# A change to a kernel

A Trainium2 kernel in raw Bass. Each change is traced through the code before it is run; then its result is given, and at the end why.

## The inputs

From the reference program:

~~~python
D_MODEL = 1024
BATCH = 1
SEQ = 512
DEPTH = 1
DEC_BATCH = 8
DEC_SEQ = 1
PAST_LEN = 1024
PAGE_SIZE = 128
MIX_WIDTH = D_MODEL
MLA_WIDTH = D_MODEL // 2
POOL_WIDTH = MIX_WIDTH - MLA_WIDTH
MLA_HEADS = 4
V_HEAD = MLA_WIDTH // MLA_HEADS
QK_NOPE = 128
QK_ROPE = 64
Q_LORA = 384
KV_LORA = 256
MLA_SCALE = (QK_NOPE + QK_ROPE) ** -0.5
Q_BLOCK = 128
POOL_WINDOWS = (2, 4, 8, 16)
POOL_GROUPS = len(POOL_WINDOWS)
POOL_GROUP_W = POOL_WIDTH // POOL_GROUPS
POOL_STATE = max(POOL_WINDOWS) - 1
N_MEM = 256
MEM_HEADS = 4
MEM_HEAD_DIM = D_MODEL // MEM_HEADS
MEM_SCALE = MEM_HEAD_DIM ** -0.5
D_FF = -(-8 * D_MODEL // (3 * 256)) * 256
IN_WIDTH = Q_LORA + KV_LORA + QK_ROPE + POOL_WIDTH
ROPE_THETA = 10000.0
EPS = 1e-6
kernel_name = "hymba_mla_pool_memxattn_step"
~~~

The reference program's inputs, by name, type and shape:

~~~text
x_prompt: float32 [1, 512, 1024]
x_sample: float32 [8, 1, 1024]
mem_prompt: float32 [1, 256, 1024]
cache_kv_latent: float32 [1, 80, 128, 256]
cache_k_rope: float32 [1, 80, 128, 64]
cache_pool: float32 [1, 8, 15, 512]
cache_mem_k: float32 [1, 8, 256, 4, 256]
cache_mem_v: float32 [1, 8, 256, 4, 256]
page_table: int32 [8, 8]
norm_mix: float32 [1, 1024]
w_in: float32 [1, 1024, 1216]
q_norm: float32 [1, 384]
w_uq: float32 [1, 384, 768]
kv_norm: float32 [1, 256]
w_uk: float32 [1, 256, 4, 128]
w_uv: float32 [1, 256, 4, 128]
w_pool: float32 [1, 4, 128, 128]
pool_scale: float32 [1, 512]
w_out: float32 [1, 1024, 1024]
norm_x: float32 [1, 1024]
mem_norm: float32 [1, 1024]
w_xq: float32 [1, 1024, 1024]
w_mk: float32 [1, 1024, 1024]
w_mv: float32 [1, 1024, 1024]
w_xo: float32 [1, 1024, 1024]
norm_ffn: float32 [1, 1024]
w_gate: float32 [1, 1024, 2816]
w_up: float32 [1, 1024, 2816]
w_down: float32 [1, 2816, 1024]
norm_final: float32 [1024]
~~~

## The kernel

This version passes the check below. Parts that the changes do not touch are left out, as marked.

~~~python
from contextlib import ExitStack
import numpy as np
import concourse.bass as bass
from concourse import mybir
F32 = mybir.dt.float32
F32R = mybir.dt.float32r
I32 = mybir.dt.int32
U32 = mybir.dt.uint32
ALU = mybir.AluOpType
ACT = mybir.ActivationFunctionType
AX = mybir.AxisListType.X
P = 128
D = 1024
KD = D // P
TP = 512
NB = 8
T = TP + NB
TH = T // 2
HALF = [(0, TH), (TH, T)]
PROMPT = [(0, TH), (TH, TP)]
NH = 4
QL, KVL, RP, PW = 384, 256, 64, 512
NOPE = 128
QH = NOPE + RP
KQ = QL // P
PAGE, NPG = 128, 8
NPHYS = 80
TPP = PAGE * NPG // P
NMEM = 256
MD = 256
FF = 2816
NF = FF // P
WINDOWS = (2, 4, 8, 16)
NST = 15
EPS = 1e-6
MLA_SCALE = float(QH) ** -0.5
MEM_SCALE = float(MD) ** -0.5
BIG = -3.0e38
G_MIX, G_X, G_FFN, G_FIN, G_MEM, G_PS, G_Q, G_KV = 0, 8, 16, 24, 32, 40, 44, 47
NG = 49
NC_CONST = 3 * P + 2 * T + 4 * 16 + 1 + NB
SQ = 32
RAW, SPL = 2, 3
RING = 7
S_IN = 0
S_UQ = S_IN + 10
S_POOL = S_UQ + 3
S_UV = S_POOL + 1
S_OUT = S_UV + 1
S_MK = S_OUT + KD
S_MV = S_MK + KD
S_XQ = S_MV + KD
S_XO = S_XQ + KD
S_FFN = S_XO + KD
S_DOWN = S_FFN + 2 * NF
DPART = [(0, 8), (8, 16), (16, 22)]
NSLOT = S_DOWN + 3 * KD
class Order:
    def __init__(self, keys):
        self.at = {k: n for n, k in enumerate(keys)}
        assert len(self.at) == len(keys)
    def __getitem__(self, key):
        return self.at[key]
def units():
    return [(h, i) for h in range(NH) for i in range(4)]
def bank_order():
# ... lines 67 to 114 left out
            o += [("cs", h + 1, 0), ("cs", h + 1, 1)]
        o += [("cpt", h, 0), ("cpt", h, 1), ("qb", 2 * h, 0), ("qb", 2 * h, 1)]
        o += [("cpv", h, 0), ("cpv", h, 1), ("qb", 2 * h + 1, 0), ("qb", 2 * h + 1, 1)]
    o += [("cmxt",), ("cmxb",), ("ctot",)]
    o += [("xo", m, f) for m in range(KD) for f in (0, 1)]
    for j in range(NF):
        o += [("g", j, 0), ("g", j, 1), ("u", j, 0), ("u", j, 1)]
        if j == 0:
            o += [("ssq", "nf", f) for f in (0, 1)]
    o += [("d", m, f) for m in range(KD) for f in (0, 1)]
    o += [("ssq", "nz", f) for f in (0, 1)]
    o += [("y", t, k) for t in range(5) for k in (0, 1)]
    return o
def val_order():
    o = [("gT",), ("xs1",)] + [("x1", c) for c in range(KD)] + [("cpT",)]
    for m in range(10):
        if m == 0:
            o += [("ms", "n1", f) for f in (0, 1)]
        if m < 3:
            o += [("cq", m, f) for f in (0, 1)]
        elif m < 5:
            o += [("ckv", m - 3, f) for f in (0, 1)]
        elif m == 5:
            o += [("krx", f) for f in (0, 1)]
        else:
            o += [("up", m - 6, f) for f in (0, 1)]
        if m == 6:
            o += [("kr", f) for f in (0, 1)]
        if m == 7:
            o += [("ms", "nq", f) for f in (0, 1)]
        if m == 8:
            o += [("ms", "nkv", f) for f in (0, 1)]
            o += [("c", r, f) for f in (0, 1) for r in (0, 1)]
    o += [("qn", h, f) for h in range(NH) for f in (0, 1)]
    o += [("qx", p, f) for p in (0, 1) for f in (0, 1)]
    o += [("pm", g) for g in range(4)]
    o += [("qr", p, f) for p in (0, 1) for f in (0, 1)]
    o += [("qls",), ("sprod",)]
    us = units()
    o += [("negm",) + us[0], ("negm",) + us[1], ("pn",) + us[0]]
    for n in range(len(us)):
        o += [("pn",) + v for v in us[n + 1:n + 2]] + [("negm",) + v for v in us[n + 2:n + 3]]
    o += [("turned", b) for b in range(NB)] + [("bias",), ("own_p",), ("spread_p",), ("rows",)]
    for m in range(KD):
        o += [("xo1", m, f) for f in (0, 1)]
        if m == 1:
            o += [("ms", "mem"), ("memn",)]
    o += [("ms", "nx", f) for f in (0, 1)]
    for m in range(KD):
        o += [("xq", m, f) for f in (0, 1)]
    o += [("cnegm", 0)]
    for h in range(NH):
        o += [("cnegm", v) for v in range(h + 1, min(h + 2, NH))] + [("cpn", h)]
    o += [("cmx",), ("cdiag",), ("cdif",), ("csum",), ("cpnorm",)]
    o += [("xo2", m, f) for m in range(KD) for f in (0, 1)]
    o += [("ms", "nf", f) for f in (0, 1)]
    for j in range(NF):
        o += [("gv", j, 0), ("gv", j, 1), ("h", j, 0), ("h", j, 1)]
    o += [("xo3", m, f) for m in range(KD) for f in (0, 1)]
    o += [("ms", "nz", f) for f in (0, 1)]
    o += [("yT", m, f) for f in (0, 1) for m in range(KD)]
    return o
def split_order():
    o = [("x1", c) for c in range(KD)] + [("xs1",)] + [("wuk", h) for h in range(NH)]
    for m in range(10):
        if m < 3:
            o += [("cq", m, f) for f in (0, 1)]
        if m == 6:
            o += [("kr", f) for f in (0, 1)]
        if m == 8:
            o += [("c", r, f) for f in (0, 1) for r in (0, 1)]
    o += [("qn", h, f) for h in range(NH) for f in (0, 1)]
    for g in range(4):
        o += [("pm", g)]
    for g in range(4):
        o += [("py", g, f) for f in (0, 1)]
        if g < 2:
            o += [("qr", g, f) for f in (0, 1)]
    o += [("cn", t) for t in range(4)]
    o += [("ql", 0, 0), ("ql", 0, 1)]
    for h, i in units():
        o += [("pt", h, i)]
        if i == 0 and h + 1 < NH:
            o += [("ql", h + 1, 0), ("ql", h + 1, 1)]
        if i == 0 and h:
            o += [("uv", h - 1)]
        if i == 3:
            o += [("pv", h, 0), ("pv", h, 1)]
    o += [("uv", NH - 1), ("ot",), ("uvs",)]
    for m in range(KD):
        o += [("xo1", m, f) for f in (0, 1)]
        if m == 1:
            o += [("mt", k) for k in range(4)]
    for j in range(16):
        if j < 8:
            o += [("mm", j)]
        if j >= 2 and j % 2 == 0 and j // 2 - 1 >= 4:
            o += [("mn", j // 2 - 1)]
    o += [("mn", 7)]
    o += [("xq", m, f) for m in range(KD) for f in (0, 1)]
    for h in range(NH):
        o += [("cpt", h, 0), ("cpt", h, 1), ("cpv", h, 0), ("cpv", h, 1)]
    o += [("co",)]
    o += [("xo2", m, f) for m in range(KD) for f in (0, 1)]
    o += [("h", j, f) for j in range(NF) for f in (0, 1)]
    return o
ROOTS = ["n1", "nq", "nkv", "mem", "nx", "nf", "nz"]
def in_value(m, f):
    if m < 3:
        return ("cq", m, f)
    if m < 5:
        return ("ckv", m - 3, f)
    return ("krx", f) if m == 5 else ("up", m - 6, f)
BY_LOW = ("ot", "wuk", "py", "ql", "pt", "uv", "pv", "uvs", "mt", "cpt", "cpv")
BY_VALUE = {
    "ssq": lambda norm, f: ("ms", norm, f),
    "gain": lambda: ("gT",), "xs": lambda: ("xs1",), "xt": lambda c: ("x1", c), "cp": lambda: ("cpT",),
    "in": in_value, "un": lambda h, f: ("qn", h, f), "ur": lambda p, f: ("qx", p, f), "qls": lambda: ("qls",),
    "o": lambda m, f: ("xo1", m, f), "xq": lambda m, f: ("xq", m, f), "xo": lambda m, f: ("xo2", m, f),
    "g": lambda j, f: ("gv", j, f), "d": lambda m, f: ("xo3", m, f),
}
def build(nc, a, consts, outs):
    (y_p, y_s, o_kvp, o_krp, o_poolp, o_mk, o_mv, o_kvs, o_krs, o_pools) = outs
    BANK, VAL, SPLIT = Order(bank_order()), Order(val_order()), Order(split_order())
    ctx = ExitStack()
    with ctx:
        base = -(-nc.sbuf_base // 64) * 64
        RB = T * 4
        where = {"at": base}
        def take(n):
            at = where["at"]
            where["at"] = at + -(-n // 32) * 32
            assert where["at"] <= nc.sbuf_usable_end, where["at"]
            return at
        def at(name, shape, dt, offset):
            return nc.alloc_sbuf_tensor_at(name, [P] + shape, dt, offset=offset)
        def keep(name, shape, dt=F32):
            return at(name, shape, dt, take(4 * int(np.prod(shape))))
        xT = keep("xT", [KD, T])
# ... lines 254 to 256 left out
        ident = keep("ident", [P])
# ... lines 258 to 265 left out
        rstd = keep("rstd", [T])
# ... lines 267 to 269 left out
        o_tmp = where["at"]
# ... lines 271 to 282 left out
        b0 = take(16 * RB)
# ... lines 284 to 342 left out
        CB, RPB = TPP * KVL * 4, TPP * RP * 4
# ... lines 344 to 351 left out
        NK = (KVL + RP) // SQ
        q_diag = at("q_diag", [NK, P // SQ, NB, NH], F32, o_wuk)
        S = at("S", [TPP, SQ], F32, o_s)
        own_nat = at("own_nat", [KVL], F32, o_s + 1024)
        PT = at("PT", [TPP, NB, NH], F32, o_s + 2048)
        o_rows = at("o_rows", [KVL], F32, o_wuk + NK * P * 4)
        PS = TPP * SQ + NH
# ... lines 359 to 385 left out
        Pc = at("Pc", [2, 2, 2, NMEM], F32, b0 + K3 * 8192)
        qcs = at("qcs", [KD, NB], F32, take(256))
        where["at"] = a0
        h_hi = keep("h_hi", [NF, T], F32R)
        h_lo = keep("h_lo", [NF, T], F32R)
        gate = keep("gate", [2, TH])
        sig = keep("sig", [2, TH])
        upv = keep("upv", [2, TH])
        hv = keep("hv", [2, TH])
        yT = at("yT", [KD, T], F32, b0)
        y_nat = at("y_nat", [2, D], F32, b0 + KD * RB)
        ps = ctx.enter_context(nc.psum_tensor("ps", [P, 8, 512], F32))
        accO = ps[:, RING]
        def sem(name):
            return ctx.enter_context(nc.semaphore(name))
        bank_full = [sem(f"bank_full{i}") for i in range(RING)]
        bank_free = [sem(f"bank_free{i}") for i in range(RING)]
        w_loaded = [sem(f"w_loaded{i}") for i in range(RAW)]
        w_hi, w_lo = sem("w_hi"), sem("w_lo")
        down_used = sem("down_used")
        val = sem("val")
        hi, lo = sem("hi"), sem("lo")
        root = sem("root")
# ... lines 409 to 420 left out
        past_mixed = sem("past_mixed")
        kv_in = [sem(f"kv_in{i}") for i in range(K3)]
        v_used = sem("v_used")
        mem_sq = sem("mem_sq")
        s_exp, c_exp = sem("s_exp"), sem("c_exp")
        sig_set = sem("sig_set")
        qcs_set = sem("qcs_set")
        stored = sem("stored")
        kv_st = sem("kv_st")
        y_st = [sem(f"y_st{i}") for i in range(2)]
        def gain(row):
            return gT[:, row:row + 1]
        def full(eng, key):
            n = BANK[key]
            eng.wait_ge(bank_full[n % RING], n // RING + 1)
            return ps[:, n % RING]
        own_frees = [0] * RING
        free_count = {}
        for n, key in enumerate(bank_order()):
            if key[0] not in BY_LOW and key[0] not in BY_VALUE:
                own_frees[n % RING] += 1
                free_count[key] = own_frees[n % RING]
        def freed(eng, key):
            if key[0] in BY_LOW:
                eng.wait_ge(lo, SPLIT[key] + 1)
            elif key[0] in BY_VALUE:
                eng.wait_ge(val, VAL[BY_VALUE[key[0]](*key[1:])] + 1)
            else:
                eng.wait_ge(bank_free[BANK[key] % RING], free_count[key])
        def frees(ins, key):
            assert key in free_count
            ins.then_inc(bank_free[BANK[key] % RING], 1)
        w_in, w_uq, w_uv = a["w_in"][0], a["w_uq"][0], a["w_uv"][0]
        def columns(w, c0, k0=0, k1=KD, n=P):
            return w[k0 * P:k1 * P, c0:c0 + n].rearrange("(k p) n -> p k n", p=P)
        slots = []
        def slot(k, n, parts):
            slots.append((k, n, parts))
        in_cols = [0, 128, 256, 384, 512, None, 704, 832, 960, 1088]
        for c0 in in_cols:
# ... lines 461 to 481 left out
        for s, (_, _, parts) in enumerate(slots):
            count[s % RAW] += 16 * len(parts)
            landed.append(count[s % RAW])
        def used(eng, s):
            if s >= S_DOWN:
                m, part = divmod(s - S_DOWN, 3)
                if part == 2:
                    full(eng, ("d", m, 1))
                else:
                    eng.wait_ge(down_used, 2 * m + part + 1)
            elif s >= S_FFN:
                j, i = divmod(s - S_FFN, 2)
# ... lines 494 to 504 left out
                           S_POOL: ("py", 3, 1), S_UV: ("uvs",)}[s])
            else:
                full(eng, ("in", s - S_IN, 1))
        def pieces(s):
            n = slots[s][0] * slots[s][1]
            return [(0, n // 2), (n // 2, n)]
        def w(s, k, c0=0, n=P):
            o = k * slots[s][1] + c0
            return whi[:, s % SPL, o:o + n], wlo[:, s % SPL, o:o + n]
        block = ctx.enter_context(nc.Block())
        @block.sync
        def _(sp):
            def load_w(s):
                if s >= RAW:
                    sp.wait_ge(w_lo, 2 * (s - RAW + 1))
                k, n, parts = slots[s]
                view = wraw[:, s % RAW, 0:k * n].rearrange("p (k n) -> p k n", k=k)
                for c0, width, src in parts:
                    sp.dma_start(view[:, :, c0:c0 + width], src).then_inc(w_loaded[s % RAW], 16)
            c = 0
            for t, n in ((ident, P), (perm, P), (mask, P)):
                sp.dma_start(t[:, :], consts[:, c:c + n]).then_inc(consts_in, 16)
                c += n
            row = 0
            for name, n in (("norm_mix", 8), ("norm_x", 8), ("norm_ffn", 8), ("norm_final", 8), ("mem_norm", 8),
                            ("pool_scale", 4), ("q_norm", 3), ("kv_norm", 2)):
                g = a[name] if name == "norm_final" else a[name][0]
                sp.dma_start(gains[row:row + n, :], g.rearrange("(c p) -> c p", p=P)).then_inc(gains_in, 16)
                row += n
            sp.dma_start(x_nat[0:NB, 4, :], a["x_sample"].rearrange("b t d -> (b t) d")).then_inc(x_in, 16)
            for t in range(4):
                sp.dma_start(x_nat[:, t, :], a["x_prompt"][0, t * P:(t + 1) * P, :]).then_inc(x_in, 16)
            load_w(0)
            load_w(1)
            sp.dma_start(wuk_raw[:, :, :], a["w_uk"][0].rearrange("(k p) h n -> p k (h n)", p=P)).then_inc(wuk_in, 16)
            sp.dma_start(cp_nat[0:NB * NST, :], a["cache_pool"][0].rearrange("b t c -> (b t) c")).then_inc(cp_in, 16)
            sp.dma_start(rope_c[:, :], consts[:, c:c + T]).then_inc(rope_in, 16)
            sp.dma_start(rope_s[:, :], consts[:, c + T:c + 2 * T]).then_inc(rope_in, 16)
            sp.dma_start(small[:, :], consts[:, c + 2 * T:]).then_inc(rope_in, 16)
            for i in range(NPG):
                rows = slice(i * P // NPG, (i + 1) * P // NPG)
                sp.dma_start(page_ids[rows, :], a["page_table"][:, i:i + 1].rearrange("b o -> o b")
                             .to_broadcast([P // NPG, NB]), allow_slow_non_contiguous=True).then_inc(ids_in, 16)
            sp.dma_start(o_pools[0, :, 0:NST - 1, :], a["cache_pool"][0, :, 1:NST, :]).then_inc(stored, 16)
            for s in range(2, S_OUT + 3):
                load_w(s)
            sp.wait_ge(lo, SPLIT["uvs",] + 1)
            for t in range(2):
                sp.dma_start(m_nat[:, t, :], a["mem_prompt"][0, t * P:(t + 1) * P, :]).then_inc(mem_in, 16)
            for s in range(S_OUT + 3, S_XO + 2):
                load_w(s)
            full(sp, ("xq", KD - 1, 1))
            for n in range(2 * NB):
                if K3 <= n < NB + K3:
                    freed(sp, ("qb", n - K3, 1))
                elif n >= K3:
                    sp.wait_ge(v_used, n - K3 - NB + 1)
                src = a["cache_mem_k" if n < NB else "cache_mem_v"][0, n % NB]
                sp.dma_start(kv_ring[:, n % K3, :, :], src.rearrange("(p m) h d -> p m (h d)", m=2)).then_inc(kv_in[n % K3], 16)
            for s in range(S_XO + 2, NSLOT):
                load_w(s)
            sp.wait_ge(stored, 16 * 7)
            sp.wait_ge(kv_st, 32)
            sp.wait_ge(y_st[0], 48)
            sp.wait_ge(y_st[1], 32)
        @block.gpsimd
        def _(gp):
            steps, done = [0], [0]
            def step(ins):
                steps[0] += 1
                ins.then_inc(gp_step, 1)
                gp.wait_ge(gp_step, steps[0])
            gp.memset(ones[:, :], 1.0).then_inc(ones_set, 1)
            gp.wait_ge(ones_set, 1)
            def squares(norm, src, chunks, at_):
                prev = {"n1": None, "nq": "n1", "nkv": "nq", "nx": "nkv", "nf": "nx", "nz": "nf"}[norm]
                for c in range(chunks):
                    for f in (0, 1):
                        if norm == "n1":
                            gp.wait_ge(val, VAL["x1", c] + 1 if f == 0 else VAL["xs1",] + 1)
                        else:
                            gp.wait_ge(val, VAL[src, c, f] + 1)
                        if c == 0 and prev:
                            full(gp, ("ssq", prev, f))
                        c0, c1 = HALF[f]
                        x = at_(c)[:, c0:c1]
                        if c == 0:
                            step(gp.tensor_tensor(acc[:, c0:c1], x, x, ALU.mult))
                        else:
                            step(gp.tensor_tensor(sq[:, :], x, x, ALU.mult))
                            ins = gp.tensor_tensor(acc[:, c0:c1], acc[:, c0:c1], sq[:, :], ALU.add)
                            if c == chunks - 1:
                                ins.then_inc(sums, 1)
                                done[0] += 1
                                gp.wait_ge(sums, done[0])
                            else:
                                step(ins)
# ... lines 602 to 609 left out
            gp.tensor_scalar(row_ids[:, :], page_ids[:, :], float(PAGE // TPP), row_in_page[:, 0:1],
                             ALU.mult, ALU.add).then_inc(rows_known, 1)
            gp.wait_ge(rows_known, 1)
            full(gp, ("in", 9, 1))
# ... lines 614 to 618 left out
            for g in range(4):
                gp.wait_ge(val, VAL["up", g, 1] + 1)
                if g:
                    gp.wait_ge(val, VAL["pm", g - 1] + 1)
                src = up[:, g, :]
                n = NST + T
# ... lines 625 to 636 left out
            for b in range(NB):
# ... lines 638 to 650 left out
                elif b == NB - 1:
                    full(gp, ("uv", NH - 1))
                    gp.wait_ge(val, VAL["turned", 0] + 1)
                for dst, src in ((past_c[b], c_rows), (past_r[b], r_rows)):
                    n = src.shape[1]
                    gp.indirect_dma_start(dst.rearrange("p j r -> p (j r)") , None, src[:, :],
                                          bass.IndirectOffsetOnAxis(row_ids[:, :][:, b:b + 1], 0)).then_inc(c_in[b], 16)
            full(gp, ("sc", NB - 1))
            gp.memset(P_pad[:, :], 0.0).then_inc(pad_set, 1)
            squares("nx", "xo1", KD, lambda c: xT[:, c, :])
            squares("nf", "xo2", KD, lambda c: xT[:, c, :])
            squares("nz", "xo3", KD, lambda c: xT[:, c, :])
        @block.scalar
        def _(act):
            splits = [0]
            def split_w(s):
                if s >= NSLOT:
                    return
                act.wait_ge(w_loaded[s % RAW], landed[s])
                if s >= SPL:
                    used(act, s - SPL)
                for c0, c1 in pieces(s):
                    act.activation(whi[:, s % SPL, c0:c1], wraw[:, s % RAW, c0:c1], ACT.Copy).then_inc(w_hi, 1)
            def high(key, dst, src, scale=1.0):
                assert SPLIT[key] == splits[0], key
                splits[0] += 1
                act.activation(dst, src, ACT.Copy, scale=scale).then_inc(hi, 1)
            def after(key):
                act.wait_ge(val, VAL[key] + 1)
            def stage(key, dst, src):
                frees(act.activation(dst, src, ACT.Copy), key)
            def roots(norm, t):
                after(("ms", norm) if norm == "mem" else ("ms", norm, 1))
                act.activation(t, t, ACT.Sqrt).then_inc(root, 1)
            split_w(0)
            after(("gT",))
# ... lines 687 to 760 left out
            def exps(n):
                h, i = us[n]
                b = full(act, ("s", h, i))
                after(("negm", h, i))
                frees(act.activation(prob[i][:, :], b[:, 0:(i + 1) * P], ACT.Exp, bias=stat[:, 1, i:i + 1],
                                     scale=MLA_SCALE, accum_out=stat[:, 2, i:i + 1]), ("s", h, i))
# ... lines 767 to 836 left out
            def cexps(h):
                after(("cnegm", h))
                for ip in (0, 1):
                    b = full(act, ("cs", h, ip))
                    for i in (0, 1):
                        c = 2 * ip + i
                        ins = act.activation(Pc[:, h % 2, ip, i, :], b[:, i * NMEM:(i + 1) * NMEM], ACT.Exp,
                                             bias=cstat[:, 1, h % 2, c:c + 1], scale=MEM_SCALE,
                                             accum_out=cstat[:, 2, h % 2, c:c + 1])
                    frees(ins, ("cs", h, ip))
# ... lines 847 to 855 left out
            after(("cdif",))
            act.activation(Pcs[:, :, :, :], Dc[:, :, :, :], ACT.Exp, scale=MEM_SCALE).then_inc(c_exp, 1)
            act.wait_ge(v_used, NB)
            high(("co",), A_hi[:, :, TP:T], accO[:, 0:KD * NB].rearrange("p (j b) -> p j b", j=KD))
# ... lines 860 to 866 left out
                split_w(S_FFN + 2 * j + 3)
                if j == 0:
                    roots("nf", rstd[:, :])
                for f, (c0, c1) in enumerate(HALF):
                    after(("gv", j, f))
                    act.activation(sig[:, f, :], gate[:, f, :], ACT.Sigmoid).then_inc(sig_set, 1)
                for f, (c0, c1) in enumerate(HALF):
                    after(("h", j, f))
                    high(("h", j, f), h_hi[:, j, c0:c1], hv[:, f, :])
            for s in range(S_DOWN + 2, NSLOT):
                split_w(s)
            roots("nz", rstd[:, :])
            for t in range(5):
                n = P if t < 4 else NB
                if t >= 2:
                    act.wait_ge(y_st[t % 2], 16 * (t // 2))
                for k in (0, 1):
                    stage(("y", t, k), y_nat[0:n, t % 2, k * 512:(k + 1) * 512], full(act, ("y", t, k))[0:n, :])
                for k in (0, 1):
                    freed(act, ("y", t, k))
                dst = y_p[0, t * P:(t + 1) * P, :] if t < 4 else y_s.rearrange("b t d -> (b t) d")
                act.dma_start(dst, y_nat[0:n, t % 2, :]).then_inc(y_st[t % 2], 16)
            assert splits[0] == len(SPLIT.at)
        @block.vector
        def _(dve):
            steps, splits, vals = [0], [0], [0]
            def step(ins):
                steps[0] += 1
                ins.then_inc(dve_step, 1)
                dve.wait_ge(dve_step, steps[0])
            def value(key, ins):
                assert VAL[key] == vals[0], key
                vals[0] += 1
                ins.then_inc(val, 1)
            def own(key):
                dve.wait_ge(val, VAL[key] + 1)
            def settle():
                dve.wait_ge(val, vals[0])
                if splits[0]:
                    dve.wait_ge(lo, splits[0])
            def rest(dst, src, high, g=None):
                if g is None:
                    return dve.tensor_tensor(dst, src, high.bitcast(F32), ALU.subtract)
                return dve.scalar_tensor_tensor(dst, src, g, high.bitcast(F32), ALU.mult, ALU.subtract)
            def low(key, dst, src, high, g=None):
                assert SPLIT[key] == splits[0], key
                splits[0] += 1
                dve.wait_ge(hi, SPLIT[key] + 1)
                rest(dst, src, high, g).then_inc(lo, 1)
            def split_w(s):
                if s >= NSLOT:
                    return
                for i, (c0, c1) in enumerate(pieces(s)):
                    dve.wait_ge(w_hi, 2 * s + i + 1)
                    rest(wlo[:, s % SPL, c0:c1], wraw[:, s % RAW, c0:c1], whi[:, s % SPL, c0:c1]).then_inc(w_lo, 1)
            def inverse_rms(norm, width, dst):
                for f, (c0, c1) in enumerate(HALF):
                    b = full(dve, ("ssq", norm, f))
                    value(("ms", norm, f), dve.tensor_scalar(dst[:, c0:c1], b[:, 0:TH], 1.0 / width, EPS, ALU.mult, ALU.add))
                dve.wait_ge(root, ROOTS.index(norm) + 1)
                step(dve.reciprocal(dst[:, :], dst[:, :]))
            def add_residual(key, out_key, m, f):
                c0, c1 = HALF[f]
                b = full(dve, key)
                settle()
                ins = dve.tensor_tensor(xT[:, m, c0:c1], b[:, 0:TH], xT[:, m, c0:c1], ALU.add)
                value(out_key, ins)
            def scaled(key, dst, r, f, out_key):
                c0, c1 = HALF[f]
                b = full(dve, key)
                settle()
                ins = dve.tensor_tensor(dst, b[:, 0:TH], r[:, c0:c1], ALU.mult)
                value(out_key, ins)
            step(dve.memset(qrs[:, :, :], 0.0))
            ins = dve.tensor_copy(gT[:, 0:NG], full(dve, ("gain",))[:, 0:NG])
# ... lines 942 to 962 left out
            def rope(x, dst, rot_key, f, out_key):
                c0, c1 = HALF[f]
                b = full(dve, rot_key)
                settle()
                dve.tensor_tensor(tmp[:, 0, :], x[:, c0:c1], rope_c[:, c0:c1], ALU.mult)
                frees(dve.tensor_tensor(tmp[:, 1, :], b[:, 0:TH], rope_s[:, c0:c1], ALU.mult), rot_key)
                freed(dve, rot_key)
                value(out_key, dve.tensor_tensor(dst[:, c0:c1], tmp[:, 0, :], tmp[:, 1, :], ALU.add))
# ... lines 971 to 1050 left out
            def over_heads(x):
                return x.unsqueeze(2).to_broadcast([P, NB, NH])
# ... lines 1053 to 1063 left out
            def maxes(n):
                h, i = us[n]
                b = full(dve, ("s", h, i))
                settle()
                step(dve.tensor_tensor(b[:, i * P:(i + 1) * P], b[:, i * P:(i + 1) * P], mask[:, :], ALU.add))
                step(dve.reduce_max(stat[:, 0, i:i + 1], b[:, 0:(i + 1) * P], AX))
                value(("negm", h, i), dve.tensor_scalar(stat[:, 1, i:i + 1], stat[:, 0, i:i + 1], -MLA_SCALE, None, ALU.mult))
            def normalise(n):
                h, i = us[n]
                freed(dve, ("s", h, i))
                step(dve.reciprocal(stat[:, 3, i:i + 1], stat[:, 2, i:i + 1]))
                value(("pn", h, i), dve.tensor_scalar(prob[i][:, :], prob[i][:, :], stat[:, 3, i:i + 1], None, ALU.mult))
            def spread_queries(i):
                if i == 0:
                    dve.wait_ge(q_zero, 1)
                for k in range(P // SQ):
                    src = qls[SQ * k:SQ * (k + 1)].rearrange("p r h b -> p r b h")
                    dve.tensor_copy(q_diag[SQ * i:SQ * (i + 1), k:KVL // SQ:P // SQ, i, :, :], src).then_inc(q_built, 1)
                for k in range(RP // SQ):
                    dve.tensor_copy(q_diag[SQ * i:SQ * (i + 1), KVL // SQ + k, i, :, :],
                                    qrs[SQ * k:SQ * (k + 1)]).then_inc(q_built, 1)
# ... lines 1085 to 1111 left out
            def gather_rows(column):
                for i, g in enumerate(groups):
                    ins = dve.tensor_copy(srow[0:SQ, i:i + 1], srow[g, column:column + 1])
                step(ins)
            def turn(b):
                dve.wait_ge(c_in[b], 32)
                if b >= 2:
                    full(dve, ("sc", b - 2))
                else:
                    full(dve, ("s", NH - 1, 3))
                dve.transpose(turned_c[:, b % 2].rearrange("p j k t -> p (j k t)"), past_c[b].rearrange("p j r -> p (j r)"))
                value(("turned", b), dve.transpose(turned_r[:, b % 2].rearrange("p j k t -> p (j k t)"),
                                                   past_r[b].rearrange("p j r -> p (j r)")))
            def own_scores(b):
                x = full(dve, ("sc", b))[:, 0:TPP * SQ].rearrange("p (j t) -> p j t", j=TPP)
                m = is_sample[:, b:b + 1]
                if b == 0:
                    ins = dve.tensor_scalar(S[:, :, :], x, m, None, ALU.mult)
                else:
                    ins = dve.scalar_tensor_tensor(S[:, :, :], x, m, S[:, :, :], ALU.mult, ALU.add)
                frees(ins, ("sc", b))
                freed(dve, ("sc", b))
# ... lines 1134 to 1164 left out
            def column_max(S, n, mxt, mxb, mx_key, diag_key):
                value(mx_key, dve.tensor_reduce(cols[:, 3], S.rearrange("p b j h -> p b h j"), AX, ALU.max))
                b = full(dve, mxt)
                ins = dve.reduce_max(cols[0:NB * NH, 2].rearrange("p b h -> p (b h)")[:, 0:1], b[0:NB * NH, 0:P], AX)
                frees(ins, mxt)
                freed(dve, mxt)
                value(diag_key, dve.tensor_scalar(diag[0:NB * NH, :], ident[0:NB * NH, 0:NB * NH],
                                                  cols[0:NB * NH, 2].rearrange("p b h -> p (b h)")[:, 0:1], None, ALU.mult))
                b = full(dve, mxb)
                frees(dve.tensor_copy(cols[:, 3].rearrange("p b h -> p (b h)"), b[:, 0:NB * NH]), mxb)
                freed(dve, mxb)
            def inner(x, n):
                return x.unsqueeze(2).to_broadcast([P, NB, n, NH])
# ... lines 1178 to 1185 left out
                    value(("ms", "mem"), dve.tensor_scalar(mem_ss[:, 2:4], mem_ss[:, 0:2], 1.0 / D, EPS, ALU.mult, ALU.add))
# ... lines 1187 to 1196 left out
            def rows(n):
                if n >= 4:
                    c = slice((n % 4) * 2 * P, (n % 4 + 1) * 2 * P)
                    low(("mn", n), mvn_lo[:, :, c], kv_nat[:, :, c], mvn_hi[:, :, c])
# ... lines 1201 to 1219 left out
            def cmaxes(h):
                for ip in (0, 1):
                    b = full(dve, ("cs", h, ip)).rearrange("p (i m) -> p i m", i=2)
                    step(dve.reduce_max(cstat[:, 0, h % 2, 2 * ip:2 * ip + 2], b, AX))
                value(("cnegm", h), dve.tensor_scalar(cstat[:, 1, h % 2, :], cstat[:, 0, h % 2, :], -MEM_SCALE, None, ALU.mult))
# ... lines 1225 to 1276 left out
                    settle()
                    ins = dve.tensor_tensor(upv[:, f, :], b[:, 0:TH], rstd[:, c0:c1], ALU.mult)
                    frees(ins, ("u", j, f))
                    freed(dve, ("u", j, f))
                    step(dve.tensor_tensor(upv[:, f, :], upv[:, f, :], gate[:, f, :], ALU.mult))
                    dve.wait_ge(sig_set, 2 * j + f + 1)
                    value(("h", j, f), dve.tensor_tensor(hv[:, f, :], upv[:, f, :], sig[:, f, :], ALU.mult))
                for f, (c0, c1) in enumerate(HALF):
                    low(("h", j, f), h_lo[:, j, c0:c1], hv[:, f, :], h_hi[:, j, c0:c1])
            for m in range(KD):
                for part in range(3):
                    split_w(S_DOWN + 3 * m + part + 2)
                for f in (0, 1):
                    add_residual(("d", m, f), ("xo3", m, f), m, f)
            inverse_rms("nz", D, rstd)
            for f, (c0, c1) in enumerate(HALF):
                for m in range(KD):
                    value(("yT", m, f), dve.scalar_tensor_tensor(yT[:, m, c0:c1], xT[:, m, c0:c1], gain(G_FIN + m),
                                                                 rstd[:, c0:c1], ALU.mult, ALU.mult))
            assert splits[0] == len(SPLIT.at) and vals[0] == len(VAL.at)
        @block.tensor
        def _(pe):
            uses, order = [0], bank_order()
            def out(key):
                n = BANK[key]
                assert n == uses[0], key
                uses[0] += 1
                if n >= RING:
                    freed(pe, order[n - RING])
                return ps[:, n % RING]
            def filled(ins, key):
                ins.then_inc(bank_full[BANK[key] % RING], 1)
            def after(key):
                pe.wait_ge(val, VAL[key] + 1)
            def split(key):
                pe.wait_ge(lo, SPLIT[key] + 1)
            def weights(s):
                pe.wait_ge(w_lo, 2 * (s + 1))
            def mm3(dst, left, right, first, last):
                pe.matmul(dst, left[0], right[0], start=first, stop=False)
                pe.matmul(dst, left[0], right[1], start=False, stop=False)
                return pe.matmul(dst, left[1], right[0], start=False, stop=last)
            def tile(key, s, rights, c0=0, n=TH, chunks=None):
                b = out(key)
                for k, right in enumerate(rights):
                    ins = mm3(b[:, 0:n], w(s, k, c0), right, k == 0, k == len(rights) - 1)
                filled(ins, key)
                return ins
            def sum_squares(norm, order):
                for f, (c0, c1) in enumerate(HALF):
                    pe.wait_ge(sums, 2 * order + f + 1)
                    key = ("ssq", norm, f)
                    filled(pe.matmul(out(key)[:, 0:TH], ones[:, :], acc[:, c0:c1], start=True, stop=True), key)
# ... lines 1330 to 1418 left out
            def latent_queries(h):
                for r in (0, 1):
                    filled(mm3(out(("ql", h, r)), (wuk_hi[:, h, r * P:(r + 1) * P], wuk_lo[:, h, r * P:(r + 1) * P]),
                               (A_hi[:, h, 0:TP], A_lo[:, h, 0:TP]), True, True), ("ql", h, r))
            def scores(h, i):
                q, n = slice(i * P, (i + 1) * P), (i + 1) * P
                b = out(("s", h, i))[:, 0:n]
                split(("ql", h, 1))
                for r in (0, 1):
                    mm3(b, (ql_hi[:, r, q], ql_lo[:, r, q]), (cT_hi[:, r, 0:n], cT_lo[:, r, 0:n]), r == 0, False)
                filled(mm3(b, (qr_hi[:, h, q], qr_lo[:, h, q]), (kr_hi[:, 0:n], kr_lo[:, 0:n]), False, True), ("s", h, i))
            def values(h):
                split(("pt", h, 3))
                for r in (0, 1):
                    b = out(("pv", h, r))
                    for j in range(4):
                        ins = mm3(b[:, j * P:TP], (cn_hi[:, j, r * P:(r + 1) * P], cn_lo[:, j, r * P:(r + 1) * P]),
                                  (PT_hi[:, j, j * P:TP], PT_lo[:, j, j * P:TP]), j == 0, j == 3)
                    filled(ins, ("pv", h, r))
            def up_values(h):
                split(("pv", h, 1))
                b = out(("uv", h))
                for r in (0, 1):
                    ins = mm3(b, w(S_UV, r, h * P), (ol_hi[:, r, :], ol_lo[:, r, :]), r == 0, r == 1)
                filled(ins, ("uv", h))
# ... lines 1444 to 1495 left out
            def softmax_sums(mxt, mx, mxb, dg, tot, total):
                b = out(mxt)
                after(mx)
                filled(pe.transpose(b[0:NB * NH, 0:P], cols[:, 3].rearrange("p b h -> p (b h)"), ident[:, :]), mxt)
                b = out(mxb)
                after(dg)
                filled(pe.matmul(b[:, 0:NB * NH], ones[0:NB * NH, :], diag[0:NB * NH, :], start=True, stop=True), mxb)
                b = out(tot)
                after(total)
                filled(pe.matmul(b[:, 0:NB * NH], ones[:, :], cols[:, 6].rearrange("p b h -> p (b h)"), start=True, stop=True), tot)
# ... lines 1506 to 1512 left out
            A = lambda c0, c1: [(A_hi[:, k, c0:c1], A_lo[:, k, c0:c1]) for k in range(KD)]
            B = lambda c0, c1: [(B_hi[:, k, c0:c1], B_lo[:, k, c0:c1]) for k in range(KD)]
# ... lines 1515 to 1527 left out
            def rows(n):
                b = out(("mn", n))
                for i in (0, 1):
                    freed(pe, ("mm", 2 * n + i))
                    for t in (0, 1):
                        ins = pe.transpose(b[:, (2 * t + i) * P:(2 * t + i + 1) * P],
                                           kv_T[:, (2 * n + i) % 4, t * P:(t + 1) * P], ident[:, :])
                filled(ins, ("mn", n))
# ... lines 1536 to 1555 left out
            def mem_scores(h):
                for ip in (0, 1):
                    b = out(("cs", h, ip))
                    for i in (0, 1):
                        q = slice((2 * ip + i) * P, (2 * ip + i + 1) * P)
                        for dc in (0, 1):
                            c = 2 * h + dc
                            ins = mm3(b[:, i * NMEM:(i + 1) * NMEM], (q_hi[:, c, q], q_lo[:, c, q]),
                                      (mkT_hi[:, c, :], mkT_lo[:, c, :]), dc == 0, dc == 1)
                    filled(ins, ("cs", h, ip))
            def spread(b):
                for k in (0, 1):
                    freed(pe, ("qt", k))
                    key = ("qb", b, k)
                    filled(pe.matmul(out(key), ident[0:NB, b:b + 1].to_broadcast([NB, P]), q_nat[0:NB, k * 512:(k + 1) * 512],
                                     start=True, stop=True), key)
# ... lines 1572 to 1610 left out
                for i, key in enumerate(("g", "u")):
                    s = S_FFN + 2 * j + i
                    weights(s)
                    for f, (c0, c1) in enumerate(HALF):
                        if j == 0 and i == 0:
                            split(("xo2", KD - 1, f))
                        ins = tile((key, j, f), s, B(c0, c1))
                if j == 0:
                    sum_squares("nf", 4)
            for m in range(KD):
                b = [out(("d", m, f)) for f in (0, 1)]
                for part, (k0, k1) in enumerate(DPART):
                    s = S_DOWN + 3 * m + part
                    weights(s)
                    for f, (c0, c1) in enumerate(HALF):
                        if m == 0 and part == 2:
                            split(("h", NF - 1, f))
                        elif m == 0:
                            split(("h", k1 - 1, f))
                        for k in range(k0, k1):
                            ins = mm3(b[f][:, 0:TH], w(s, k - k0), (h_hi[:, k, c0:c1], h_lo[:, k, c0:c1]), k == 0, k == NF - 1)
                        if part == 2:
                            filled(ins, ("d", m, f))
                    if part < 2:
                        ins.then_inc(down_used, 1)
            sum_squares("nz", 5)
            for t in range(5):
                n = P if t < 4 else NB
                c = t * P
                after(("yT", KD - 1, 0 if c + n <= TH else 1))
                for k in (0, 1):
                    b = out(("y", t, k))
                    for i in range(4):
                        ins = pe.transpose(b[0:n, i * P:(i + 1) * P], yT[:, 4 * k + i, c:c + n], ident[:, :])
                    filled(ins, ("y", t, k))
            assert uses[0] == len(BANK.at)
_INS = ["x_prompt", "x_sample", "mem_prompt", "cache_kv_latent", "cache_k_rope", "cache_pool", "cache_mem_k",
        "cache_mem_v", "page_table", "norm_mix", "w_in", "q_norm", "w_uq", "kv_norm", "w_uk", "w_uv", "w_pool",
        "pool_scale", "w_out", "norm_x", "mem_norm", "w_xq", "w_mk", "w_mv", "w_xo", "norm_ffn", "w_gate", "w_up",
        "w_down", "norm_final"]
_OUTS = [(1, TP, D), (NB, 1, D), (1, 1, TP, KVL), (1, 1, TP, RP), (1, 1, NST, PW), (1, 1, NMEM, NH, MD),
         (1, 1, NMEM, NH, MD), (1, NB, 1, KVL), (1, NB, 1, RP), (1, NB, NST, PW)]
def constants():
    f = np.float32
# ... lines 1655 to 1672 left out
def kernel(**inputs):
# ... lines 1674 to 1677 left out
    for name in _INS:
        x = np.ascontiguousarray(inputs[name])
        arrays[f"in_{name}_dram"] = x
        aps[name] = nc.dram_tensor(f"in_{name}_dram", x.shape, mybir.dt.from_np(x.dtype), kind="ExternalInput").ap()
    table = constants()
    arrays["in_consts_dram"] = table
    consts = nc.dram_tensor("in_consts_dram", table.shape, F32, kind="ExternalInput").ap()
    outs = [nc.dram_tensor(f"out_{i}_dram", shape, F32, kind="ExternalOutput").ap() for i, shape in enumerate(_OUTS)]
# ... lines 1686 to 1689 left out
~~~

## The check

Each version is built for the chip and then run in the instruction-level simulator with its race detector on. The run must end, and the outputs must be finite and agree with the reference within bounds. A version can fail by a data race, a semaphore race, a deadlock, NaN or inf, wrong values, a read of memory that it has not written, or a refusal by the build. The simulator fills memory that was never written with NaN and refuses most reads of bytes that still belong to an earlier tile.

## Change 1, to the kernel above

~~~diff
--- before.py
+++ after.py
@@ -121,9 +121,11 @@
         o += [("g", j, 0), ("g", j, 1), ("u", j, 0), ("u", j, 1)]
         if j == 0:
             o += [("ssq", "nf", f) for f in (0, 1)]
-    o += [("d", m, f) for m in range(KD) for f in (0, 1)]
-    o += [("ssq", "nz", f) for f in (0, 1)]
-    o += [("y", t, k) for t in range(5) for k in (0, 1)]
+    for m in range(KD):
+        o += [("d", m, f) for f in (0, 1)]
+        if m == 5:
+            o += [("y", t, 0) for t in range(5)]
+    o += [("y", t, 1) for t in range(5)] + [("z", 0), ("z", 1)]
     return o
 def val_order():
     o = [("gT",), ("xs1",)] + [("x1", c) for c in range(KD)] + [("cpT",)]
@@ -170,9 +172,11 @@
     o += [("ms", "nf", f) for f in (0, 1)]
     for j in range(NF):
         o += [("gv", j, 0), ("gv", j, 1), ("h", j, 0), ("h", j, 1)]
-    o += [("xo3", m, f) for m in range(KD) for f in (0, 1)]
-    o += [("ms", "nz", f) for f in (0, 1)]
-    o += [("yT", m, f) for f in (0, 1) for m in range(KD)]
+    for m in range(KD):
+        o += [("xo3", m, f) for f in (0, 1)]
+        if m == 5:
+            o += [("y", t, 0) for t in range(5)]
+    o += [("y", t, 1) for t in range(5)] + [("z", 0), ("z", 1), ("ms", "nz"), ("yinv",)] + [("yout", t) for t in (0, 2, 4)]
     return o
 def split_order():
     o = [("x1", c) for c in range(KD)] + [("xs1",)] + [("wuk", h) for h in range(NH)]
@@ -232,6 +236,7 @@
     "in": in_value, "un": lambda h, f: ("qn", h, f), "ur": lambda p, f: ("qx", p, f), "qls": lambda: ("qls",),
     "o": lambda m, f: ("xo1", m, f), "xq": lambda m, f: ("xq", m, f), "xo": lambda m, f: ("xo2", m, f),
     "g": lambda j, f: ("gv", j, f), "d": lambda m, f: ("xo3", m, f),
+    "y": lambda t, k: ("y", t, k),
 }
 def build(nc, a, consts, outs):
     (y_p, y_s, o_kvp, o_krp, o_poolp, o_mk, o_mv, o_kvs, o_krs, o_pools) = outs
@@ -392,8 +397,11 @@
         sig = keep("sig", [2, TH])
         upv = keep("upv", [2, TH])
         hv = keep("hv", [2, TH])
-        yT = at("yT", [KD, T], F32, b0)
-        y_nat = at("y_nat", [2, D], F32, b0 + KD * RB)
+        x_rows = at("x_rows", [5, D], F32, b0)
+        g_row = at("g_row", [D], F32, b0 + 5 * D * 4)
+        y_ss = at("y_ss", [5, 3], F32, o_tmp)
+        y_rstd = at("y_rstd", [5], F32, o_tmp + 64)
+        squared = at("squared", [4, 512], F32, b0 + 6 * D * 4)
         ps = ctx.enter_context(nc.psum_tensor("ps", [P, 8, 512], F32))
         accO = ps[:, RING]
         def sem(name):
@@ -427,7 +435,10 @@
         qcs_set = sem("qcs_set")
         stored = sem("stored")
         kv_st = sem("kv_st")
-        y_st = [sem(f"y_st{i}") for i in range(2)]
+        y_st = sem("y_st")
+        g_row_in = sem("g_row_in")
+        y_sq = sem("y_sq")
+        y_act = sem("y_act")
         def gain(row):
             return gT[:, row:row + 1]
         def full(eng, key):
@@ -511,6 +522,12 @@
         def w(s, k, c0=0, n=P):
             o = k * slots[s][1] + c0
             return whi[:, s % SPL, o:o + n], wlo[:, s % SPL, o:o + n]
+        def rows_of(t):
+            return P if t < 4 else NB
+        def store_y(eng, t):
+            n = rows_of(t)
+            dst = y_p[0, t * P:(t + 1) * P, :] if t < 4 else y_s.rearrange("b t d -> (b t) d")
+            eng.dma_start(dst, x_rows[0:n, t, :]).then_inc(y_st, 16)
         block = ctx.enter_context(nc.Block())
         @block.sync
         def _(sp):
@@ -563,10 +580,15 @@
                 sp.dma_start(kv_ring[:, n % K3, :, :], src.rearrange("(p m) h d -> p m (h d)", m=2)).then_inc(kv_in[n % K3], 16)
             for s in range(S_XO + 2, NSLOT):
                 load_w(s)
+                if s == S_DOWN + 6:
+                    full(sp, ("u", NF - 1, 1))
+                    sp.dma_start(g_row[:, :], a["norm_final"].rearrange("(o d) -> o d", o=1).to_broadcast([P, D])).then_inc(g_row_in, 16)
+            for t in range(0, 5, 2):
+                sp.wait_ge(val, VAL["yout", t] + 1)
+                store_y(sp, t)
             sp.wait_ge(stored, 16 * 7)
             sp.wait_ge(kv_st, 32)
-            sp.wait_ge(y_st[0], 48)
-            sp.wait_ge(y_st[1], 32)
+            sp.wait_ge(y_st, 80)
         @block.gpsimd
         def _(gp):
             steps, done = [0], [0]
@@ -659,7 +681,6 @@
             gp.memset(P_pad[:, :], 0.0).then_inc(pad_set, 1)
             squares("nx", "xo1", KD, lambda c: xT[:, c, :])
             squares("nf", "xo2", KD, lambda c: xT[:, c, :])
-            squares("nz", "xo3", KD, lambda c: xT[:, c, :])
         @block.scalar
         def _(act):
             splits = [0]
@@ -873,19 +894,28 @@
                 for f, (c0, c1) in enumerate(HALF):
                     after(("h", j, f))
                     high(("h", j, f), h_hi[:, j, c0:c1], hv[:, f, :])
-            for s in range(S_DOWN + 2, NSLOT):
-                split_w(s)
-            roots("nz", rstd[:, :])
+            def row_squares(t, k, x):
+                n, made = rows_of(t), 5 * k + t
+                if made >= 4:
+                    act.wait_ge(y_sq, made - 3)
+                act.activation(squared[0:n, made % 4, 0:x.shape[1]], x[0:n], ACT.Square, accum_out=y_ss[0:n, t, k:k + 1]).then_inc(y_sq, 1)
+            for m in range(KD):
+                for part in range(3):
+                    split_w(S_DOWN + 3 * m + part + 2)
+                if m == 5:
+                    for t in range(5):
+                        row_squares(t, 0, full(act, ("y", t, 0)))
             for t in range(5):
-                n = P if t < 4 else NB
-                if t >= 2:
-                    act.wait_ge(y_st[t % 2], 16 * (t // 2))
-                for k in (0, 1):
-                    stage(("y", t, k), y_nat[0:n, t % 2, k * 512:(k + 1) * 512], full(act, ("y", t, k))[0:n, :])
-                for k in (0, 1):
-                    freed(act, ("y", t, k))
-                dst = y_p[0, t * P:(t + 1) * P, :] if t < 4 else y_s.rearrange("b t d -> (b t) d")
-                act.dma_start(dst, y_nat[0:n, t % 2, :]).then_inc(y_st[t % 2], 16)
+                row_squares(t, 1, full(act, ("y", t, 1))[:, 0:3 * P])
+            for t in range(5):
+                row_squares(t, 2, full(act, ("z", t // 4))[:, t % 4 * P:(t % 4 + 1) * P])
+            after(("ms", "nz"))
+            act.activation(y_rstd[:, :], y_rstd[:, :], ACT.Sqrt).then_inc(root, 1)
+            after(("yinv",))
+            for t in (1, 3):
+                act.activation(x_rows[:, t, :], x_rows[:, t, :], ACT.Copy, scale=y_rstd[:, t:t + 1]).then_inc(y_act, 1)
+                act.wait_ge(y_act, t // 2 + 1)
+                store_y(act, t)
             assert splits[0] == len(SPLIT.at)
         @block.vector
         def _(dve):
@@ -1283,16 +1313,39 @@
                     value(("h", j, f), dve.tensor_tensor(hv[:, f, :], upv[:, f, :], sig[:, f, :], ALU.mult))
                 for f, (c0, c1) in enumerate(HALF):
                     low(("h", j, f), h_lo[:, j, c0:c1], hv[:, f, :], h_hi[:, j, c0:c1])
+            def gained_rows(t, k, width):
+                n = rows_of(t)
+                b = full(dve, ("y", t, k))
+                if k == 0:
+                    dve.wait_ge(y_sq, t + 1)
+                ins = dve.tensor_tensor(x_rows[0:n, t, 512 * k:512 * k + width], b[0:n, 0:width], g_row[0:n, 512 * k:512 * k + width], ALU.mult)
+                value(("y", t, k), ins)
+            dve.memset(y_ss[:, :, :], 1.0)
             for m in range(KD):
                 for part in range(3):
                     split_w(S_DOWN + 3 * m + part + 2)
                 for f in (0, 1):
                     add_residual(("d", m, f), ("xo3", m, f), m, f)
-            inverse_rms("nz", D, rstd)
-            for f, (c0, c1) in enumerate(HALF):
-                for m in range(KD):
-                    value(("yT", m, f), dve.scalar_tensor_tensor(yT[:, m, c0:c1], xT[:, m, c0:c1], gain(G_FIN + m),
-                                                                 rstd[:, c0:c1], ALU.mult, ALU.mult))
+                if m == 5:
+                    dve.wait_ge(g_row_in, 16)
+                    for t in range(5):
+                        gained_rows(t, 0, 4 * P)
+            for t in range(5):
+                gained_rows(t, 1, 3 * P)
+            b = full(dve, ("z", 0))
+            value(("z", 0), dve.tensor_tensor(x_rows[:, 0:4, 7 * P:D], b[:, 0:4 * P].rearrange("p (t c) -> p t c", t=4),
+                                              g_row[:, 7 * P:D].unsqueeze(1).to_broadcast([P, 4, P]), ALU.mult))
+            b = full(dve, ("z", 1))
+            value(("z", 1), dve.tensor_tensor(x_rows[0:NB, 4, 7 * P:D], b[0:NB, 0:P], g_row[0:NB, 7 * P:D], ALU.mult))
+            dve.wait_ge(y_sq, 15)
+            step(dve.tensor_reduce(y_rstd[:, :], y_ss[:, :, :], AX, ALU.add))
+            value(("ms", "nz"), dve.tensor_scalar(y_rstd[:, :], y_rstd[:, :], 1.0 / D, EPS, ALU.mult, ALU.add))
+            dve.wait_ge(root, ROOTS.index("nz") + 1)
+            value(("yinv",), dve.reciprocal(y_rstd[:, :], y_rstd[:, :]))
+            own(("yinv",))
+            for t in (0, 2, 4):
+                n = rows_of(t)
+                value(("yout", t), dve.tensor_scalar(x_rows[0:n, t, :], x_rows[0:n, t, :], y_rstd[0:n, t:t + 1], None, ALU.mult))
             assert splits[0] == len(SPLIT.at) and vals[0] == len(VAL.at)
         @block.tensor
         def _(pe):
@@ -1617,6 +1670,12 @@
                         ins = tile((key, j, f), s, B(c0, c1))
                 if j == 0:
                     sum_squares("nf", 4)
+            def turn_rows(key, t, chunks):
+                n, c = rows_of(t), t * P
+                b = out(key)
+                for i, m in enumerate(chunks):
+                    ins = pe.transpose(b[0:n, i * P:(i + 1) * P], xT[:, m, c:c + n], ident[:, :])
+                filled(ins, key)
             for m in range(KD):
                 b = [out(("d", m, f)) for f in (0, 1)]
                 for part, (k0, k1) in enumerate(DPART):
@@ -1633,16 +1692,20 @@
                             filled(ins, ("d", m, f))
                     if part < 2:
                         ins.then_inc(down_used, 1)
-            sum_squares("nz", 5)
+                if m == 5:
+                    after(("xo3", 3, 1))
+                    for t in range(5):
+                        turn_rows(("y", t, 0), t, range(4))
+            after(("xo3", KD - 2, 1))
             for t in range(5):
-                n = P if t < 4 else NB
-                c = t * P
-                after(("yT", KD - 1, 0 if c + n <= TH else 1))
-                for k in (0, 1):
-                    b = out(("y", t, k))
-                    for i in range(4):
-                        ins = pe.transpose(b[0:n, i * P:(i + 1) * P], yT[:, 4 * k + i, c:c + n], ident[:, :])
-                    filled(ins, ("y", t, k))
+                turn_rows(("y", t, 1), t, range(4, 7))
+            after(("xo3", KD - 1, 1))
+            b = out(("z", 0))
+            for t in range(4):
+                ins = pe.transpose(b[:, t * P:(t + 1) * P], xT[:, KD - 1, t * P:(t + 1) * P], ident[:, :])
+            filled(ins, ("z", 0))
+            b = out(("z", 1))
+            filled(pe.transpose(b[0:NB, 0:P], xT[:, KD - 1, TP:T], ident[:, :]), ("z", 1))
             assert uses[0] == len(BANK.at)
 _INS = ["x_prompt", "x_sample", "mem_prompt", "cache_kv_latent", "cache_k_rope", "cache_pool", "cache_mem_k",
         "cache_mem_v", "page_table", "norm_mix", "w_in", "q_norm", "w_uq", "kv_norm", "w_uk", "w_uv", "w_pool",
~~~

### Trace

1. The hunks, in order.
- `bank_order`: after ("d",5,*) come five ("y",t,0). The tail after ("d",7,1) is five ("y",t,1), then ("z",0) and ("z",1). ("ssq","nz",*) goes.
- `val_order`: y values after ("xo3",5,1). The tail is y(t,1), z0, z1, ("ms","nz"), ("yinv",), ("yout",0/2/4).
- `BY_VALUE`: "y" banks are freed through `val`.
- Buffers: `yT` and `y_nat` go. `x_rows`, `g_row` and `squared` sit at b0; `y_ss` and `y_rstd` at o_tmp.
- Semaphores: one `y_st`, plus `g_row_in`, `y_sq` and `y_act`. Helpers `rows_of` and `store_y`.
- SP: loads `g_row` after slot S_DOWN+6, stores t=0,2,4, waits `y_st` 80.
- Pool: the "nz" squares are removed.
- ACT: `row_squares`, the square root, scaling and stores of t=1,3.
- DVE: memset of `y_ss`, `gained_rows`, z products, the sum, reciprocal and scaling.
- PE: `turn_rows` at m=5 and at the end, plus the z transposes.

2. Banks. Let y(0,0) have position N.
- y(0,0) reuses the bank of N-7, which is d(2,1). y(4,0) reuses N-3, d(4,1), freed by xo3(4,1).
- d(6,0) is N+5 and reuses d(5,0). d(6,1) reuses d(5,1).
- d(7,0) is N+7 and reuses y(0,0). d(7,1) reuses y(1,0).
- y(0,1) is N+9 and reuses y(2,0). y(2,1) reuses y(4,0), and y(3,1) and y(4,1) reuse d(6,0) and d(6,1).
- z0 is N+14 and reuses d(7,0). z1 reuses d(7,1).

The z keys are in neither table, so `free_count` counts them, but nothing reuses their banks and nothing waits on that count. The PE order is the list order, so `assert n == uses[0]` holds.

3. Can PE overwrite a y(t,0) bank that ACT still reads? The release is val y(t,0), issued by DVE after `dve.wait_ge(y_sq, t + 1)`. ACT raises `y_sq` on its read of that bank, so the release covers both readers. The y(t,1) and z banks are the last seven positions and have no later writer. Closed.

4. Deadlock around m=5.
- PE needs slot S_DOWN+17 for d(5,1). ACT and DVE split it at m=5, part 0.
- Slot S_DOWN+19, at part 2, has `used` of S_DOWN+17, which is full d(5,1). PE reaches that with slots already split.
- PE then waits xo3(3,1) and fills y(0..4,0). DVE does d(5,*), then waits `g_row_in` 16.
- SP issues that load after load_w(S_DOWN+6), whose wait is w_lo 2*(S_DOWN+4), the split of S_DOWN+3. That split needs down_used 2, which PE raises at m=0. full(u, NF-1, 1) is met earlier.
- ACT squares y(0..4,0) and DVE follows with `y_sq` 1..5.
- PE at m=6 needs slots up to S_DOWN+20. Slots 18 and 19 are split at m=5, and slot 20 at m=6, part 0, after DVE's gained rows. Nothing in those rows needs d(6). At m=7 PE needs val y(1,0), already issued.

No cycle is present.

5. Value order on DVE: xo3(0..5), y(0..4,0), xo3(6..7), y(0..4,1), z0, z1, ms nz, yinv, yout 0,2,4. This matches `val_order`. `step` does not touch `val`. ROOTS.index("nz")+1 is 7, and the new Sqrt makes the seventh `root` increment in place of the removed call.

6. Space at b0. `x_rows` takes 5*4096 = 20480, `g_row` reaches 24576, and `squared` adds 4*2048 to end at 32768. b0 reserved 16*2080 = 33280, so it fits. `y_ss` is 60 bytes, and `y_rstd` starts at 64 and takes 20.

7. Who else holds b0 at that time? FFN operand B plausibly sits there; its placement is left out. The `g_row` DMA waits full(u, NF-1, 1), by which PE has finished every g and u tile. DVE writes `x_rows` only after `g_row_in`, and ACT writes `squared` only after full y(0,0), later in PE order. h_hi must coexist with B in the FFN, so the d matmuls do not read from B's bytes. What else lies at o_tmp is left out and is not guessed at.

8. `y_ss`: is the memset ordered before ACT's `accum_out`? The memset precedes the DVE instruction that raises xo3(3,1). PE waits on that, and ACT waits on PE's y(0,0). The Trainium skill calls the VectorE queue strict FIFO, and `rope` relies on a later DVE completion in the same way. Rows 8..127 of t=4 keep 1.0, so the sum is 3 there and the root is finite. All 15 writes are covered by `dve.wait_ge(y_sq, 15)`.

9. The `squared` slots. made=4 waits `y_sq` 1, and made=14 waits 11, which is made 10, the earlier user of slot 2. ACT alone increments `y_sq`, so no foreign increment can meet the wait. Widths 512+384+128 give 1024, matching `1.0 / D`.

10. PE reads of xT. Chunks 0..3 come after xo3(3,1), chunks 4..6 after xo3(6,1), and chunk 7 after xo3(7,1). Both halves are complete for tile t=2, whose columns 256..383 cross TH=260. DVE writes only other m meanwhile. Shapes: xT[:,m,c:c+8] transposes to b[0:8,128], and z1 reads xT[:,7,512:520]. Each later read of `b[0:n]` stays in rows written.

11. The end. The step and value on `y_rstd` alternate through `dve_step`, `val`, `root` and `val`. ACT's scaling of x_rows 1 and 3 waits yinv, later than all gained rows and z values in DVE order. DVE waits `own(("yinv",))` before it reads `x_rows` and `y_rstd`. Each engine writes different t. Stores wait yout or `y_act` 1, 2. Five DMAs of 16 give 80, and the final wait needs all of them. The pointer scale in an ACT Copy fits `out = func(scale * in + bias)`.

12. Removed blocks. Pool's nz squares, PE's `sum_squares("nz", 5)` and DVE's `inverse_rms("nz", ...)` go together, so no printed wait asks for `sums` above the remaining count. `used` still finds full ("d",m,1).

13. Do ACT and DVE touch one bank at once? For y(t,0) no, because DVE waits `y_sq`. For y(t,1), z0 and z1, both wait only `full`, and `gained_rows` skips the `y_sq` wait when k is 1. Both accesses are reads of unchanging data. The Trainium skill states that on silicon even ACT read against DVE read on one bank and quadrant raises PSUM_COLLISION. The data are not raced in the read/write sense, as nobody writes these banks afterwards. Whether the simulator's detector reports two reads is not settled by the printed lines. It is the one open risk.

14. Weighing. Order, banks, space, counts and values close. The riskiest new access that closes is the y(t,0) bank with two readers, closed by `dve.wait_ge(y_sq, t + 1)`. The unordered reads of y(t,1) and z could be reported as a bank conflict; no write is involved. The forecast is a pass, with B as the alternative.

Verdict before the run: it passes the check (chance of passing: 66 in 100).

### Result

The version failed with a data race.

~~~text
PsumBankConflict: PSUM bank conflict (core 0): Activation READ(ps) and the earlier DVE READ(ps) both use PSUM bank 3, partitions 0-31, and nothing orders them: the earlier instruction is DVE instruction #1163 and engine Activation is only synchronized with DVE instructions through #1160.
Prior Instruction I-4909 : DVE TensorTensor wait:S[bank_full3]>=54 out=[dt.float32@x_rows_186_set+512:[[5120, 128], [1, 384]]] in=[dt.float32@ps_set+1536:[[4096, 128], [1, 384]], dt.float32@g_row_187_set+512:[[1024, 128], [1, 384]]] op=AluOpType.mult  update:S[val]++1
Current Instruction I-2140 : ACT Activation wait:S[y_sq]>=2 out=[dt.float32@squared_190_set+512:[[2048, 128], [1, 384]], dt.float32@y_ss_188_set+1:[[15, 128], [1, 1]]] in=[dt.float32@ps_set+1536:[[4096, 128], [1, 384]], 0, 1, 0] func=ActivationFunctionType.Square  update:S[y_sq]++1
~~~

## Trying a fix

Step 13 found this fault. DVE #1163 is `gained_rows(0, 1, 3 * P)`, x_rows+512 from bank 3; Activation's Square into y_ss+1 is made=5, whose `y_sq` >= 2 guards only its `squared` slot. DVE's reads of y(t,1), z0 and z1 need counts 6..10, 14 and 15.

~~~diff
--- before.py
+++ after.py
@@ -1317,6 +1317,5 @@
                 n = rows_of(t)
                 b = full(dve, ("y", t, k))
-                if k == 0:
-                    dve.wait_ge(y_sq, t + 1)
+                dve.wait_ge(y_sq, 5 * k + t + 1)
                 ins = dve.tensor_tensor(x_rows[0:n, t, 512 * k:512 * k + width], b[0:n, 0:width], g_row[0:n, 512 * k:512 * k + width], ALU.mult)
                 value(("y", t, k), ins)
@@ -1334,9 +1333,10 @@
                 gained_rows(t, 1, 3 * P)
             b = full(dve, ("z", 0))
+            dve.wait_ge(y_sq, 14)
             value(("z", 0), dve.tensor_tensor(x_rows[:, 0:4, 7 * P:D], b[:, 0:4 * P].rearrange("p (t c) -> p t c", t=4),
                                               g_row[:, 7 * P:D].unsqueeze(1).to_broadcast([P, 4, P]), ALU.mult))
             b = full(dve, ("z", 1))
+            dve.wait_ge(y_sq, 15)
             value(("z", 1), dve.tensor_tensor(x_rows[0:NB, 4, 7 * P:D], b[0:NB, 0:P], g_row[0:NB, 7 * P:D], ALU.mult))
-            dve.wait_ge(y_sq, 15)
             step(dve.tensor_reduce(y_rstd[:, :], y_ss[:, :, :], AX, ALU.add))
             value(("ms", "nz"), dve.tensor_scalar(y_rstd[:, :], y_rstd[:, :], 1.0 / D, EPS, ALU.mult, ALU.add))
~~~

Every DVE read of a y or z bank now follows ACT's last read of it: 5*k+t+1 counts through the matching square, and z0 needs made 10 to 13. ACT's squares wait only for PE and `y_sq`, never for the later DVE products, so no cycle arises. The wait for 15 moves earlier and still covers the sum. The remaining risk is a hidden fault in the closing square root, scaling or stores. Chance of passing: 90 in 100.

The patched version passed the check.

The pass confirms that the ordered reads satisfy the check and that `val_order` and the semaphore counts still agree; the patched version was not run on a chip. The patch cures the fault with real order. The waits for z0 and z1 were not tested apart from the first hunk.

## Why change 1 failed

Two engines on one bank and 32-partition quadrant must be ordered, reads against reads included: the message and the Trainium skill's PSUM page both say so. Before the change ACT alone read the y banks, through `stage`. A run on a chip could go wrong: the page measures overlapping ScalarE and VectorE reads raising `PSUM_COLLISION`, mostly with wrong data.

The trace in hindsight. Step 14 went wrong: the order that it says closes was missing for the y(t,1) and z banks, and its forecast of a pass failed. Step 13 found the exact pair and cited the collision rule, then weakened it with "The data are not raced in the read/write sense". It left open that the detector might ignore two reads, although the rule it had just cited counts them as a collision. Its z suspicion follows from the same rule; the run of the failing version stopped before the z banks, and the patched version orders them.

Step 4 miscounts. With `RAW, SPL = 2, 3`, load_w(S_DOWN+6) waits for `w_lo` 2*(S_DOWN+5), the split of S_DOWN+4; that split needs `down_used` 2. Slot S_DOWN+19 waits for the use of S_DOWN+16, `down_used` 12, not for full d(5,1). No cycle follows either way.

Step 8 leaned on queue FIFO to order the memset's completion. The patched version keeps the memset unchanged and passes.

To carry over. When a change lets two engines access the same 32-partition quadrant of one PSUM bank, whether they read or write, check that semaphores order the two accesses for every tile, including the branch that skips the wait; a shared "bank full" wait orders neither against the other.
